# A change to a kernel

A Trainium2 kernel in raw Bass. Each change is traced through the code before it is run; then its result is given, and at the end why.

## The inputs

From the reference program:

~~~python
D_MODEL = 1024
BATCH = 1
SEQ = 256
DEPTH = 2
F32 = jnp.float32
EPS = 1e-6
NEG = -1e30
FORCE = 1e9
D_MIX = D_MODEL
D_LRU = D_MIX // 4
D_ATT = D_MIX // 2
D_CONV = D_MIX - D_LRU - D_ATT
LRU_BLOCKS = 4
LRU_BW = D_LRU // LRU_BLOCKS
LRU_CONV_W = 4
LRU_C = 8.0
HEAD_DIM = 64
N_HEADS = D_ATT // HEAD_DIM
N_KV = 2
GQA = N_HEADS // N_KV
KV_W = N_KV * HEAD_DIM
ROPE_THETA = 10000.0
CMP_LEN = 32
CMP_STRIDE = 16
CMP_HID = 256
SLC_LEN = 64
SLC_TOPN = 16
WINDOW = 512
Q_BLOCK = 128
CONV_K = 31
MOE_GROUPS = 4
MOE_EXPERTS = 4
MOE_TOPK = 2
MOE_HID = 512
IN_SIZES = [D_LRU, D_LRU, D_ATT, KV_W, KV_W, KV_W, KV_W, KV_W, KV_W, 3 * N_HEADS, 2 * D_CONV]
IN_COLS = sum(IN_SIZES)
kernel_name = 'hybrid_rglru_nsa_conformer_hmoe_adaln'
~~~

The reference program's inputs, by name, type and shape:

~~~text
x: float32 [1, 256, 1024]
c: float32 [1, 1024]
positions: int32 [1, 256]
ada_w: float32 [2, 1024, 6144]
ada_b: float32 [2, 6144]
norm1_g: float32 [2, 1024]
norm2_g: float32 [2, 1024]
w_in: float32 [2, 1024, 2328]
lru_conv_w: float32 [2, 4, 256]
lru_conv_b: float32 [2, 256]
lru_wa: float32 [2, 4, 64, 64]
lru_ba: float32 [2, 256]
lru_wx: float32 [2, 4, 64, 64]
lru_bx: float32 [2, 256]
lru_lambda: float32 [2, 256]
cmp_k_w1: float32 [2, 2048, 256]
cmp_k_w2: float32 [2, 256, 64]
cmp_v_w1: float32 [2, 2048, 256]
cmp_v_w2: float32 [2, 256, 64]
cmp_pos_k: float32 [2, 32, 64]
cmp_pos_v: float32 [2, 32, 64]
cnv_dw_w: float32 [2, 31, 256]
cnv_dw_b: float32 [2, 256]
cnv_ln_g: float32 [2, 256]
cnv_ln_b: float32 [2, 256]
out_norm_g: float32 [2, 1024]
w_out: float32 [2, 1024, 1024]
moe_rg_w: float32 [2, 1024, 4]
moe_rg_b: float32 [2, 4]
moe_re_w: float32 [2, 4, 1024, 4]
moe_re_b: float32 [2, 4, 4]
moe_w_gate: float32 [2, 4, 4, 1024, 512]
moe_w_up: float32 [2, 4, 4, 1024, 512]
moe_w_down: float32 [2, 4, 4, 512, 1024]
final_norm_g: float32 [1024]
~~~

## The kernel

This version passes the check below. Parts that the changes do not touch are left out, as marked.

~~~python
import numpy as np
import concourse.bass as bass
from concourse import mybir
from contextlib import ExitStack
P = 128
D = 1024
S = 256
TT = S // P
L = 2
KD = D // P
D_LRU, D_ATT, D_CONV = 256, 512, 256
HD, NH, NKV = 64, 8, 2
GQA = NH // NKV
CMP_LEN, CMP_STRIDE, CMP_HID = 32, 16, 256
NCMP = (S - CMP_LEN) // CMP_STRIDE + 1
LRU_W, CONV_K = 4, 31
NG, NE, FH = 4, 4, 512
EPS = 1e-6
NEG = -1e30
THETA = 10000.0
# ... lines 21 to 27 stand in the diff
def layout(fields):
    at, out = 0, {}
# ... lines 30 to 57 left out
    put("iota", np.tile(p + 1, (P, 1)))
# ... lines 59 to 85 left out
class Waits:
    def __init__(self):
        self.n, self.turn, self.per, self.start = {}, None, {}, {}
    def __call__(self, name, by=1):
        self.n[name] = self.n.get(name, 0) + by
        return self.now(name)
    def now(self, name):
        if self.turn is None:
            return self.n[name]
        return self.turn * self.per[name] + self.n[name]
    def loop(self, turn, per):
        self.turn, self.per, self.start = turn, per, dict(self.n)
    def end(self, turns):
        for name, n in self.n.items():
            if n != self.start.get(name, 0):
# ... lines 101 to 119 stand in the diff
def place(l, name):
# ... lines 121 to 127 stand in the diff
        def sb(name, shape, dt=f32):
            return ctx.enter_context(nc.sbuf_tensor(name, shape, dt))
        def sems(names, prefix=""):
            return {n: ctx.enter_context(nc.semaphore(prefix + n)) for n in names}
# ... lines 132 to 134 left out
        x = sb("x", [P, TT, D])
        xn = sb("xn", [P, TT, D])
        hT = sb("hT", [P, KD, S])
# ... lines 138 to 144 stand in the diff
        sc = sb("sc", [P, KD])
        stat = sb("stat", [P, 8])
# ... lines 147 to 153 left out
        vwin = sb("vwin", [P, TT, P + 3 * NH])
        gates = sb("gates", [P, TT, NH, 3])
# ... lines 156 to 164 stand in the diff
        mx = sb("mx", [P, NH, 4])
        sums = sb("sums", [P, TT, 3, NH])
        coef = sb("coef", [P, TT, 3, NH])
        cmx = sb("cmx", [P, NH])
        we = sb("we", [P, TT, NE])
        rt = sb("rt", [P, 256])
        flag = sb("flag", [1, 2], i32)
        sel = sb("sel", [P, TT, P])
        selT = sb("selT", [P, TT, P])
        wslot = sb("wslot", [P, NE])
        gcur = sb("gcur", [P, 8])
# ... lines 176 to 184 stand in the diff
        otmp = hT[:, 6:8, :].rearrange("p a b -> p (a b)")
        scmp = hT[:, 4, 0:NH * NCMP]
# ... lines 187 to 197 left out
        bank = [ctx.enter_context(nc.psum_tensor(f"bank{i}", [P, 512], f32)) for i in range(8)]
        opsum = bank[6:8]
        q = sems(SEMS + PASS_SEMS)
        second = [sems(PASS_SEMS, f"second{l}_") for l in range(L)]
        loaded = [ctx.enter_context(nc.semaphore(f"loaded{i}")) for i in range(NSLOT)]
        loaded2 = [[ctx.enter_context(nc.semaphore(f"second{l}_loaded{i}")) for i in range(3)] for l in range(L)]
        def C(name, rows=P):
            return const[:rows, CONST[name][0]:CONST[name][1]]
        def W(l, name):
            return param[l][:, PARAM[name][0]:PARAM[name][1]]
        def abank(k):
            return bank[(k - 1) % 3]
        def dbank(k):
            return bank[3 + (k - 1) % 3]
        ident, ones = C("ident"), C("ones")
# ... lines 213 to 216 left out
        def k3(ap, k):
            return ap.rearrange("p (k n) -> p k n", k=k)
# ... lines 219 to 225 stand in the diff
                return m[name], value
            return m[name], turn * TURNS[name] + (value - back * TURNS[name])
        @block.tensor
        def _(pe):
            n = Waits()
            mm = nc.tensor.matmul
# ... lines 232 to 239 left out
            def proj_tok(b, l, name, c0, width):
                w = k3(slot_of(l, name)[:, :], KD) if name != "win" else \
                    k3(slot_of(l, name)[:, 0:KD * (C_WIN[1] - C_WIN[0])], KD)
                for t in range(TT):
                    for k in range(KD):
                        last = mm(b[:, t * width:(t + 1) * width], hT[:, k, t * P:(t + 1) * P],
                                  w[:, k, c0:c0 + width], start=(k == 0), stop=(k == KD - 1))
                return last
# ... lines 248 to 265 stand in the diff
                for k in range(KD):
                    last = mm(b[:, k:k + 1], acc[:, (6 * l + part) % 3, k:D:KD], ones[:, 0:1], start=True, stop=True)
                last.then_inc(q["dve_full"], 1)
            def mod_row(part, l):
                pe.wait_ge(q["acc_ready"], n("acc_ready"))
                pe.wait_ge(q["bias_row"], n("bias_row", 16))
                for h in range(2):
                    b = act_job("row", l, part, h)
# ... lines 274 to 280 stand in the diff
                for j in range(KD // 2):
                    b = act_job("hT", l, norm, j) if j % 2 == 0 else dve_job("hT", l, norm, j)
# ... lines 283 to 286 left out
                    last.then_inc(q["act_full" if j % 2 == 0 else "dve_full"], 1)
# ... lines 288 to 293 left out
            def attention(l, t):
# ... lines 295 to 306 left out
                for i in range(NH + 3):
# ... lines 308 to 315 left out
                        nc.tensor.transpose(b[0:NH * NCMP, 0:P], scmp, ident).then_inc(q["act_full"], 1)
                    if 2 <= i < NH + 2:
                        h = i - 2
                        key = ("pT", (l * TT + t) * NH + h)
# ... lines 320 to 338 left out
                b = dve_job("ocmp", l, t)
# ... lines 340 to 417 stand in the diff
            mod_cols(0, 0)
            mod_cols(0, 1)
            for l in range(L):
                rows_to_hT(l, 0)
                arrived(l, "conv")
                for h in range(2):
                    last = proj_ch(act_job("conv", l, h), l, "conv", h * D_CONV, 2).then_inc(q["act_full"], 1)
# ... lines 425 to 546 left out
                last.then_inc(q["dve_full"], 1)
# ... lines 548 to 550 left out
                mm(b[:, 0:NG], C("tri"), oh[:, 0, :], start=True, stop=True)
                mm(b[:, NG:2 * NG], ones, oh[:, 0, :], start=True, stop=False)
# ... lines 553 to 573 stand in the diff
            A = nc.scalar.activation
            def step(ins):
                return ins.then_inc(q["act_steps"], 1)
            def own():
# ... lines 578 to 586 stand in the diff
            def row_roots():
# ... lines 588 to 591 left out
                A(stat[:, 2:4], stat[:, 0:2], ACT.Sqrt, bias=C("eps"), scale=1.0 / D).then_inc(q["norm_root"], 1)
            def rows_to_hT(norm):
                act.wait_ge(q["modcols"], n("modcols"))
                for j in (0, 2):
                    b = full()
                    for i in range(2):
                        k = 2 * j + i
# ... lines 599 to 632 stand in the diff
            A(sinT[:, :], arena[:, 0:S], ACT.Sin)
            A(cosT[:, :], arena[:, S:2 * S], ACT.Sin).then_inc(q["trig"], 1)
            act.wait_ge(q["lam_a"], n("lam_a"))
            A(ltmp[:, :, 2:4], ltmp[:, :, 0:2], ACT.Exp, scale=-1.0).then_inc(q["lam_e"], 1)
            act.wait_ge(q["lam_w"], n("lam_w"))
            A(ltmp[:, :, 8:10], ltmp[:, :, 4:6], ACT.Ln).then_inc(q["lam_ln"], 1)
            act.wait_ge(q["consts"], 16 * (1 + L))
# ... lines 640 to 646 stand in the diff
                b = full()
                A(cth, b[:, :], ACT.Tanh, scale=0.5).then_inc(q["act_free"], 1)
                evac(xlp[:, :, LRU_W - 1:])
                b = full()
                A(glg, b[:, :], ACT.Gelu_apprx_tanh).then_inc(q["act_free"], 1)
# ... lines 652 to 656 left out
                for i, dst in enumerate((thr, thi)):
                    b = full()
                    for ct in range(2):
                        last = A(dst[:, ct, :], b[:, ct * S:(ct + 1) * S], ACT.Tanh,
                                 bias=lamb[:, l, 2 + 2 * i + ct:3 + 2 * i + ct], scale=0.5)
# ... lines 662 to 665 left out
                for ct in range(2):
                    last = A(tv[:, ct, :], thr[:, ct, :], ACT.Tanh, bias=lamb[:, l, ct:ct + 1],
                             scale=lamb[:, l, ct:ct + 1])
# ... lines 669 to 677 left out
                A(crs, b[:, 0:S], ACT.Sqrt, bias=C("eps"), scale=1.0 / D_CONV).then_inc(q["act_free"], 1)
                b = full()
                A(lrs, b[:, 0:S], ACT.Sqrt, bias=C("eps"), scale=1.0 / D_LRU).then_inc(q["act_free"], 1)
# ... lines 681 to 683 left out
                for ct in range(2):
                    last = A(cacc[:, ct, :], cacc[:, ct, :], ACT.Silu, bias=W(l, "lnb")[:, ct:ct + 1],
                             scale=W(l, "lng")[:, ct:ct + 1])
# ... lines 687 to 692 stand in the diff
                      ACT.Gelu_apprx_tanh).then_inc(q["act_free"], 1)
                evac(kcmp[:, :], NKV * NCMP)
                evac(grow[:, 0:CH])
                evac(grow[:, CH:D])
                for t in range(TT):
                    w = (t + 1) * P
                    act.wait_ge(q["cmp_s"], n("cmp_s"))
                    A(scmp, scmp, ACT.Exp, scale=HD ** -0.5).then_inc(q["cmp_p"], 1)
# ... lines 701 to 715 left out
                for t in range(TT):
# ... lines 717 to 723 stand in the diff
                evac(grow[:, 0:CH])
                evac(grow[:, CH:D])
                act.wait_ge(q["lg_ready"], n("lg_ready"))
# ... lines 727 to 741 stand in the diff
            row_roots()
        @block.vector
        def _(vec):
            n = Waits()
            made = Waits()
            V = nc.vector
            def step(ins, name="dve_steps"):
                made(name)
                return ins.then_inc(q[name], 1)
            def own(name="dve_steps"):
                vec.wait_ge(q[name], made.now(name))
            def do(ins, name="dve_steps"):
                step(ins, name)
                own(name)
            def wait_drained(*key):
# ... lines 757 to 763 stand in the diff
                return V.tensor_scalar(out_, in_, s1, s2, op0, op1)
            def halves(ap):
                return ap.rearrange("p (a b) -> p a b", a=2)
            def modulation(part):
                for h in range(2):
                    name = "ada" + str(2 * part + h)
                    s, before = place(0, name)
                    vec.wait_ge(loaded[s], 16 * (before + 1))
                    w = k3(ring[s][:, :], KD)
                    dst = acc[:, part, h * CH:(h + 1) * CH]
# ... lines 774 to 832 left out
                        do(V.tensor_copy(pT[(i - 2) % 3][:, 0:2 * w], b[:, 0:2 * w]), "dve_free")
# ... lines 834 to 843 left out
                do(V.tensor_tensor(heads(oatt[t]), heads(b[:, :]), weight(0), ALU.mult), "dve_free")
# ... lines 845 to 850 left out
            gsel, own1 = rt[:, 58:60], rt[:, 158:160]
            def select_tokens():
                do(ts(gcur[:, 1:3], gsel, gcur[:, 0:1], None, ALU.is_equal))
                do(V.tensor_tensor(gcur[:, 3:5], gcur[:, 1:3], own1, ALU.mult))
# ... lines 855 to 897 stand in the diff
                for t in range(TT):
                    for h in range(2):
                        b = full()
                        dst = x[:, t, h * CH:(h + 1) * CH]
                        step(V.tensor_tensor(dst, b[:, :], dst, ALU.add), "dve_free")
                vec.wait_ge(m["dve_free"], made.now("dve_free"))
            def credits(m):
                vec.sem_inc(m["dve_free"], 3)
# ... lines 906 to 912 stand in the diff
            vec.wait_ge(q["consts"], 16 * (1 + L))
# ... lines 914 to 954 left out
            for l in range(L):
# ... lines 956 to 961 stand in the diff
                cw = W(l, "ccw").rearrange("p (a b) -> p a b", a=2)
                for j in range(CONV_K):
                    for ct in range(2):
                        if j:
                            vec.wait_ge(q["dve_steps"], made.now("dve_steps") - 1 + (j == CONV_K - 1 and ct))
# ... lines 967 to 1069 left out
                        do(V.tensor_tensor(ropa, b[:, :], grow[:, h * CH:(h + 1) * CH], ALU.mult), "dve_free")
# ... lines 1071 to 1126 left out
                do(V.memset(gcur[:, 0:1], 0.0))
                select_tokens()
# ... lines 1129 to 1134 stand in the diff
                    moe_pass(q, n, made, l, "loop")
                    n.end(NG)
                    made.end(NG)
                more = vec.value_load(flag[0:1, 0:1], min_val=0, max_val=1)
                with vec.If(more > 0):
                    m2, made2 = second[l], Waits()
                    credits(m2)
                    made2("dve_free", 3)
                    def do2(ins, name="dve_steps"):
                        ins.then_inc(m2[name], 1)
                        vec.wait_ge(m2[name], made2(name))
                    do2(V.tensor_copy(gcur[:, 0:1], rt[:, 169:170]))
                    do2(ts(own1, own1, -float(P), None, ALU.add))
                    do2(ts(gcur[:, 1:3], gsel, gcur[:, 0:1], None, ALU.is_equal))
                    do2(V.tensor_tensor(gcur[:, 3:5], gcur[:, 1:3], own1, ALU.mult))
# ... lines 1150 to 1156 stand in the diff
            do(V.reciprocal(stat[:, 4:6], stat[:, 2:4]))
            for t in range(TT):
# ... lines 1159 to 1161 left out
        def _(pool):
            made = Waits()
            made("acc_ready", 2)
            def do(ins, name="pool_steps"):
                ins.then_inc(q[name], 1)
                pool.wait_ge(q[name], made(name))
            def modulation(l, part, names, last_use):
                pool.wait_ge(*last_use)
                for h, (ring_l, name) in enumerate(names):
                    s, before = place(ring_l, name)
# ... lines 1172 to 1191 left out
                                   sem_at(q, written["cols", l, 3 + part]))
        @block.sync
        def _(sync):
# ... lines 1195 to 1225 left out
            first, rest = GROUP[:NSLOT], GROUP[NSLOT:]
            for l in range(L):
                head = HEADS[l]
                for i, name in enumerate(head):
                    if l == 0 and i < 2:
                        continue
# ... lines 1232 to 1257 stand in the diff
                            sync.wait_ge(*sem_at(second[l], used["second", l, GROUP[j - 3]]))
                        load_expert(l, name, g2, loaded2[l][j % 3])
                    for name in GROUP[-3:]:
                        sync.wait_ge(*sem_at(second[l], used["second", l, name]))
            for t in range(TT):
                sync.wait_ge(q["out_ready"], t + 1)
                sync.dma_start(out[0, t * P:(t + 1) * P, :], xn[:, t, :]).then_inc(q["stored"], 16)
# ... lines 1265 to 1324 left out
~~~

## The check

Each version is built for the chip and then run in the instruction-level simulator with its race detector on. The run must end, and the outputs must be finite and agree with the reference within bounds. A version can fail by a data race, a semaphore race, a deadlock, NaN or inf, wrong values, a read of memory that it has not written, or a refusal by the build. The simulator fills memory that was never written with NaN and refuses most reads of bytes that still belong to an earlier tile.

## Change 1, to the kernel above

~~~diff
--- before.py
+++ after.py
@@ -21,7 +21,9 @@
 LP = CMP_LEN * HD // P
 CH = 512
 SLOT = 4096
-NSLOT = 6
+NSLOT = 4
+QT = SLOT // 4
+NQ = 3
 NC6 = 6 * D
 IN_COLS = 2328
 C_CONV, C_LRU, C_Q, C_KV, C_WIN = (1816, 2328), (0, 512), (512, 1024), (1024, 1536), (1536, 1816)
@@ -101,19 +103,23 @@
                 assert n - self.start.get(name, 0) == self.per[name], (name, n - self.start.get(name, 0))
                 self.n[name] += (turns - 1) * self.per[name]
         self.turn = None
-PASS_SEMS = ("act_full", "act_free", "dve_full", "dve_free", "dve_steps", "sel_ready", "hidT_read", "ys_ready")
-TURNS = {"act_full": 1 + 2 * NE, "act_free": 1 + 2 * NE, "dve_full": 4 + NE + 4, "dve_free": 4 + NE + 4,
-         "dve_steps": 2 + 4 + 1, "sel_ready": 1, "hidT_read": NE, "ys_ready": 1}
+PASS_SEMS = ("act_full", "act_free", "dve_full", "dve_free", "dve_steps", "sel_ready", "ys_ready", "hi_ready",
+             "lo_ready", "split_free", "operand_hi", "xg_ready")
+TURNS = {"act_full": 2, "act_free": NE + 2, "dve_full": 2 + NE + 1 + 4, "dve_free": 2 + NE + NE + 1 + 4,
+         "dve_steps": 6, "sel_ready": 1, "ys_ready": 1, "hi_ready": 4 * 3 * NE, "lo_ready": 4 * 3 * NE,
+         "split_free": 4 * 3 * NE, "operand_hi": NE + 1, "xg_ready": 1}
+TURNS["act_jobs"], TURNS["dve_jobs"] = TURNS["act_free"], TURNS["dve_free"]
 SEMS = ("consts", "c_in", "x_in", "sc_ready", "bias_row", "acc_ready", "acc_read", "modcols", "norm_root", "xn_ready",
         "conv_sum", "conv_sq", "conv_sd", "conv_ln", "conv_silu", "conv_sq2", "lru_conv", "lru_at", "lru_q",
         "lru_root", "lru_sq", "rope_ready", "gate_th", "cmp_s", "cmp_p", "s_ready", "p_ready", "pT_read",
         "o_free", "att_ss", "att_root", "att_n", "y_ready", "lg_ready", "lg_exp", "top_d", "top_exp",
         "routed", "lam_a", "lam_e", "lam_w", "lam_ln", "angle", "trig", "x_done", "act_steps", "gain_in",
         "out_ready", "stored", "pool_steps")
-OWN = ("ada4", "conv", "lru", "q", "kv", "ada5", "win", "cmpk", "cmpv", "ada6", "ada7", "ada8", "ada9", "ada10",
+OWN = ("conv", "lru", "q", "ada4", "kv", "win", "ada5", "ada6", "cmpk", "cmpv", "ada7", "ada8", "ada9", "ada10",
        "ada11")
 HEADS = [(("ada0", "ada1", "ada2", "ada3") if l == 0 else ()) + OWN +
          (("next0", "next1", "out0", "out1", "next2", "next3") if l < L - 1 else ("out0", "out1")) for l in range(L)]
+GATHER = ((0, 1, 2), (3, 4, 5), (6, 7))
 GROUP = ("g0", "u0", "g1", "u1", "d0", "g2", "u2", "d1", "g3", "u3", "d2", "d3")
 BEFORE = [sum(len(HEADS[i]) + NG * len(GROUP) for i in range(l)) for l in range(L)]
 TURN = len(GROUP) // NSLOT
@@ -121,7 +127,7 @@
     c = BEFORE[l] + (HEADS[l].index(name) if name in HEADS[l] else len(HEADS[l]) + GROUP.index(name))
     return c % NSLOT, c // NSLOT
 def build(nc, d, out):
-    f32, i32 = mybir.dt.float32, mybir.dt.int32
+    f32, i32, f32r = mybir.dt.float32, mybir.dt.int32, mybir.dt.float32r
     ALU, ACT, X = mybir.AluOpType, mybir.ActivationFunctionType, mybir.AxisListType.X
     ctx = ExitStack()
     with ctx:
@@ -138,7 +144,6 @@
         yT = sb("yT", [P, KD, S])
         acc = sb("acc", [P, 3, D])
         grow = sb("grow", [P, D])
-        brow = sb("brow", [1, D])
         cols = sb("cols", [P, 4, KD])
         amul = sb("amul", [P, 2, KD])
         scin = sb("scin", [P, KD])
@@ -156,9 +161,13 @@
         hidc = sb("hidc", [P, 2, 2, NKV * NCMP])
         kcmp = sb("kcmp", [P, NKV * NCMP])
         vcmp = sb("vcmp", [NCMP, NKV, HD])
-        vblk = sb("vblk", [NH * NCMP, NH, HD])
         xlp = sb("xlp", [P, 2, LRU_W - 1 + S])
         vp = sb("vp", [P, 2, CONV_K - 1 + S])
+        vblk = vp[:, :, :].rearrange("p a b -> p (a b)")[0:NH * NCMP, 0:NH * HD].rearrange("p (h e) -> p h e", h=NH)
+        wh = [sb(f"wh{i}", [P, QT], f32r) for i in range(NQ)]
+        wl = [sb(f"wl{i}", [P, QT], f32r) for i in range(NQ)]
+        xgh, xgl = (sb(name, [P, KD, P], f32r) for name in ("xgh", "xgl"))
+        hidTh, hidTl = ([sb(f"{name}{i}", [P, FH], f32r) for i in range(2)] for name in ("hidTh", "hidTl"))
         cacc = sb("cacc", [P, 2, S])
         lamb = sb("lamb", [P, L, 6])
         ltmp = sb("ltmp", [P, L, 12])
@@ -176,9 +185,9 @@
         arena = sb("arena", [P, 3072])
         silu = [arena[:, 0:512], arena[:, 512:1024]]
         hid = [arena[:, 1024:1536], arena[:, 1536:2048]]
-        hidT = [arena[:, 2048:2560], arena[:, 2560:3072]]
+        xg = arena[:, 2048:3072].rearrange("p (k c) -> p k c", c=P)
         ys = raw[:, 0:4, :].rearrange("p a b -> p (a b)")
-        xg = yT[:, 0:4, :].rearrange("p a (b c) -> p (a b) c", c=P)
+        brow = {2: xn[0:1, 1, :], 5: arena[0:1, 2 * D:3 * D]}
         sp = [arena[:, 512 * i:512 * (i + 1)] for i in range(3)]
         pT = [arena[:, 1536 + 512 * i:2048 + 512 * i] for i in range(3)]
         oatt = [hT[:, 2 * t:2 * t + 2, :].rearrange("p a b -> p (a b)") for t in range(TT)]
@@ -219,7 +228,7 @@
         def slot_of(l, name):
             return ring[place(l, name)[0]]
         block = ctx.enter_context(nc.Block())
-        written, drained, used = {}, {}, {}
+        written, drained, used, bank_of = {}, {}, {}, {}
         def sem_at(m, mark, turn=None, back=0):
             name, value = mark
             if turn is None:
@@ -248,18 +257,22 @@
             def arrived(l, name):
                 s, before = place(l, name)
                 pe.wait_ge(loaded[s], 16 * (before + 1))
-            def act_job(*key):
-                pe.wait_ge(q["act_free"], n("act_free"))
-                k = n.n["act_free"]
-                written[key], drained[key] = ("act_full", k), ("act_free", k + 3)
-                return abank(k)
-            def dve_job(*key):
-                pe.wait_ge(q["dve_free"], n("dve_free"))
-                k = n.n["dve_free"]
-                written[key], drained[key] = ("dve_full", k), ("dve_free", k + 3)
-                return dbank(k)
-            def wait_drained(*key):
-                pe.wait_ge(*sem_at(q, drained[key]))
+            def job(which, key, m, n, signalled):
+                full, free = which + "_full", which + "_free"
+                pe.wait_ge(m[free], n(free))
+                if signalled:
+                    n(full)
+                    written[key] = full, n.n[full]
+                k = n.n[free]
+                drained[key] = free, k + 3
+                bank_of[key] = abank(k) if which == "act" else dbank(k)
+                return bank_of[key]
+            def act_job(*key, m=q, n=n, signalled=True):
+                return job("act", key, m, n, signalled)
+            def dve_job(*key, m=q, n=n, signalled=True):
+                return job("dve", key, m, n, signalled)
+            def wait_drained(*key, m=q, n=n):
+                pe.wait_ge(*sem_at(m, drained[key], n.turn))
             def mod_cols(l, part):
                 b = dve_job("cols", l, part)
                 pe.wait_ge(q["acc_ready"], n("acc_ready"))
@@ -274,7 +287,7 @@
                     last = mm(b[:, :], ones, acc[:, (6 * l + part) % 3, h * CH:(h + 1) * CH], start=True, stop=False)
                     if h:
                         last.then_inc(q["acc_read"], 1)
-                    last = mm(b[:, :], C("ones", 1), brow[0:1, h * CH:(h + 1) * CH], start=False, stop=True)
+                    last = mm(b[:, :], C("ones", 1), brow[part][:, h * CH:(h + 1) * CH], start=False, stop=True)
                     last.then_inc(q["act_full"], 1)
             def rows_to_hT(l, norm):
                 pe.wait_ge(q["xn_ready"], n("xn_ready"))
@@ -340,78 +353,84 @@
                 wait_drained("pcT", l, t)
                 mm(b[:, :], pcT[0:NH * NCMP, :], vblk[:, :, :].rearrange("p a b -> p (a b)"),
                    start=True, stop=True).then_inc(q["dve_full"], 1)
-            def moe_pass(m, n, l, kind, wait_chunk):
-                def act_job(*key):
-                    pe.wait_ge(m["act_free"], n("act_free"))
-                    k = n.n["act_free"]
-                    key = (kind, l) + key
-                    written[key], drained[key] = ("act_full", k), ("act_free", k + 3)
-                    return abank(k)
-                def dve_job(*key):
-                    pe.wait_ge(m["dve_free"], n("dve_free"))
-                    k = n.n["dve_free"]
-                    key = (kind, l) + key
-                    written[key], drained[key] = ("dve_full", k), ("dve_free", k + 3)
-                    return dbank(k)
-                def wait_drained(*key):
-                    pe.wait_ge(*sem_at(m, drained[(kind, l) + key], n.turn))
+            def gather(m, n, l, kind):
                 pe.wait_ge(m["sel_ready"], n("sel_ready"))
-                b = dve_job("weights")
-                for t in range(TT):
-                    last = mm(b[:, 0:NE], sel[:, t, :], we[:, t, :], start=(t == 0), stop=(t == TT - 1))
-                last.then_inc(m["dve_full"], 1)
-                b = dve_job("selT")
-                for t in range(TT):
-                    last = nc.tensor.transpose(b[:, t * P:(t + 1) * P], sel[:, t, :], ident)
-                last.then_inc(m["dve_full"], 1)
-                for ks in ((0, 1, 2, 3), (4, 5), (6, 7)):
-                    b = act_job("gather", 0) if ks[0] == 0 else dve_job("gather", ks[0])
+                for ks in GATHER:
+                    ring_of, name = (dve_job, "dve_full") if ks is GATHER[-1] else (act_job, "act_full")
+                    b = ring_of(kind, l, "gather", ks[0], m=m, n=n)
                     for i, k in enumerate(ks):
                         for t in range(TT):
                             last = mm(b[:, i * P:(i + 1) * P], xn[:, t, k:D:KD], sel[:, t, :],
                                       start=(t == 0), stop=(t == TT - 1))
-                    last.then_inc(m["act_full" if ks[0] == 0 else "dve_full"], 1)
-                wait_drained("gather", 0)
-                wait_drained("gather", 6)
-                def up(e):
-                    for c in "gu":
-                        b = act_job("g", e) if c == "g" else dve_job("u", e)
-                        wait_chunk(c + str(e))
-                        w = k3(slot_of(l, c + str(e))[:, :], KD)
-                        for k in range(KD):
-                            last = mm(b[:, :], xg[:, k, :], w[:, k, :], start=(k == 0), stop=(k == KD - 1))
-                        last.then_inc(m["act_full" if c == "g" else "dve_full"], 1)
-                        used[kind, l, c + str(e)] = written[kind, l, c, e]
-                def down(e):
-                    b = act_job("hidT", e)
-                    wait_drained("u", e)
+                    last.then_inc(m[name], 1)
+            def moe_pass(m, n, l, kind):
+                def adrain(*key, signalled=True):
+                    return act_job(kind, l, *key, m=m, n=n, signalled=signalled)
+                def vdrain(*key, signalled=True):
+                    return dve_job(kind, l, *key, m=m, n=n, signalled=signalled)
+                def selection():
+                    b = vdrain("weights")
+                    for t in range(TT):
+                        last = mm(b[:, 0:NE], sel[:, t, :], we[:, t, :], start=(t == 0), stop=(t == TT - 1))
+                    last.then_inc(m["dve_full"], 1)
+                    b = vdrain("selT")
+                    for t in range(TT):
+                        last = nc.tensor.transpose(b[:, t * P:(t + 1) * P], sel[:, t, :], ident)
+                    last.then_inc(m["dve_full"], 1)
+                def quarter(products):
+                    i = n.n.get("hi_ready", 0) % NQ
+                    pe.wait_ge(m["hi_ready"], n("hi_ready"))
+                    for w, part in ((wh[i], 0), (wh[i], 1), (wl[i], 0)):
+                        if w is wl[i]:
+                            pe.wait_ge(m["lo_ready"], n("lo_ready"))
+                        for dst, left, c, start, stop in products:
+                            last = mm(dst, left[part], w[:, c:c + CH], start=start and w is wh[i] and part == 0,
+                                      stop=stop and w is wl[i])
+                    last.then_inc(m["split_free"], 1)
+                    n("split_free")
+                def up(c, e):
+                    b = (adrain if c == "g" else vdrain)(c, e, signalled=False)
+                    for i in range(4):
+                        quarter([(b[:, :], (xgh[:, k, :], xgl[:, k, :]), (k % 2) * CH, k == 0, k == KD - 1)
+                                 for k in (2 * i, 2 * i + 1)])
+                    written[kind, l, c, e] = ("split_free", n.n["split_free"] + NQ)
+                def transpose(e):
+                    b = vdrain("hidT", e)
+                    wait_drained(kind, l, "u", e, m=m, n=n)
                     for j in range(FH // P):
                         last = nc.tensor.transpose(b[:, j * P:(j + 1) * P], hid[e % 2][:, j:FH:FH // P], ident)
-                    last.then_inc(m["act_full"], 1)
-                    wait_drained("hidT", e)
-                    wait_chunk("d" + str(e))
-                    w = k3(slot_of(l, "d" + str(e))[:, :], FH // P)
-                    for h in range(2):
-                        for j in range(FH // P):
-                            last = mm(opsum[h][:, :], hidT[e % 2][:, j * P:(j + 1) * P], w[:, j, h * CH:(h + 1) * CH],
-                                      start=(e == 0 and j == 0), stop=(e == NE - 1 and j == FH // P - 1))
-                    last.then_inc(m["hidT_read"], 1)
-                    hidT_reads[0] += 1
-                    used[kind, l, "d" + str(e)] = ("hidT_read", hidT_reads[0])
-                hidT_reads = [n.n.get("hidT_read", 0)]
-                up(0)
-                up(1)
+                    last.then_inc(m["dve_full"], 1)
+                def down(e):
+                    wait_drained(kind, l, "hidT", e, m=m, n=n)
+                    for j in range(FH // P):
+                        left = tuple(part[e % 2][:, j * P:(j + 1) * P] for part in (hidTh, hidTl))
+                        quarter([(opsum[h][:, :], left, h * CH, e == 0 and j == 0, e == NE - 1 and j == FH // P - 1)
+                                 for h in range(2)])
+                    written[kind, l, "d", e] = ("split_free", n.n["split_free"] + NQ)
+                pe.wait_ge(m["xg_ready"], n("xg_ready"))
+                up("g", 0)
+                up("u", 0)
+                selection()
+                up("g", 1)
+                transpose(0)
+                up("u", 1)
                 down(0)
-                up(2)
+                up("g", 2)
+                transpose(1)
+                up("u", 2)
                 down(1)
-                up(3)
+                up("g", 3)
+                transpose(2)
+                up("u", 3)
                 down(2)
+                transpose(3)
+                if kind == "loop":
+                    gather(m, n, l, kind)
                 down(3)
-                n.n["hidT_read"] = hidT_reads[0]
                 pe.wait_ge(m["ys_ready"], n("ys_ready"))
                 for t in range(TT):
                     for h in range(2):
-                        b = dve_job("scatter", t, h)
+                        b = vdrain("scatter", t, h)
                         mm(b[:, :], selT[:, t, :], ys[:, h * CH:(h + 1) * CH], start=True, stop=True)\
                             .then_inc(m["dve_full"], 1)
             pe.wait_ge(q["consts"], 16 * (1 + L))
@@ -553,21 +572,17 @@
                 mm(b[:, NG:2 * NG], C("tri"), oh[:, 1, :], start=False, stop=True)
                 mm(b[:, 2 * NG:3 * NG], ones, oh[:, 0, :], start=True, stop=False)
                 mm(b[:, 2 * NG:3 * NG], ones, oh[:, 1, :], start=False, stop=True).then_inc(q["dve_full"], 1)
-                def wait_chunk(name):
-                    s, before = place(l, name)
-                    pe.wait_ge(loaded[s], n.turn * (16 * TURN) + 16 * (before + 1))
+                gather(q, n, l, "first")
                 with pe.Fori(0, NG) as g:
                     n.loop(g, TURNS)
-                    moe_pass(q, n, l, "loop", wait_chunk)
+                    moe_pass(q, n, l, "loop")
                     n.end(NG)
-                n("sel_ready")
                 pe.wait_ge(q["routed"], l + 1)
                 full = pe.value_load(flag[0:1, 0:1], min_val=0, max_val=1)
                 with pe.If(full > 0):
-                    def wait_chunk2(name):
-                        j = GROUP.index(name)
-                        pe.wait_ge(loaded2[l][j % 3], 16 * (j // 3 + 1))
-                    moe_pass(second[l], Waits(), l, "second", wait_chunk2)
+                    n2 = Waits()
+                    gather(second[l], n2, l, "second")
+                    moe_pass(second[l], n2, l, "second")
         @block.scalar
         def _(act):
             n = Waits()
@@ -578,9 +593,9 @@
                 act.wait_ge(q["act_steps"], n("act_steps"))
             def full():
                 act.wait_ge(q["act_full"], n("act_full"))
-                return abank(n.n["act_full"])
+                return abank(n("act_jobs"))
             def own_drain():
-                act.wait_ge(q["act_free"], n.n["act_full"] + 3)
+                act.wait_ge(q["act_free"], n.n["act_jobs"] + 3)
             def evac(dst, src_cols=512, rows=P):
                 b = full()
                 return A(dst, b[0:rows, 0:src_cols], ACT.Copy).then_inc(q["act_free"], 1)
@@ -599,34 +614,62 @@
                         last = A(hT[:, k, :], b[:, i * S:(i + 1) * S], ACT.Identity,
                                  bias=cols[:, 2 * norm, k:k + 1], scale=amul[:, norm, k:k + 1])
                     last.then_inc(q["act_free"], 1)
-            def moe_pass(m, n, l, kind):
-                def full():
+            def gather(m, n, l, kind, between=lambda: None):
+                for ks in GATHER[:-1]:
                     act.wait_ge(m["act_full"], n("act_full"))
-                    return abank(n.n["act_full"])
-                b = full()
-                for k in range(4):
-                    last = A(xg[:, k, :], b[:, k * P:(k + 1) * P], ACT.Identity,
-                             bias=cols[:, 2, k:k + 1], scale=amul[:, 1, k:k + 1])
-                last.then_inc(m["act_free"], 1)
+                    n("act_jobs")
+                    b = abank(n.n["act_jobs"])
+                    for i, k in enumerate(ks):
+                        last = A(xg[:, k, :], b[:, i * P:(i + 1) * P], ACT.Identity,
+                                 bias=cols[:, 2, k:k + 1], scale=amul[:, 1, k:k + 1])
+                    last.then_inc(m["act_free"], 1)
+                between()
+                act.wait_ge(*sem_at(m, drained[kind, l, "gather", 3], n.turn))
+                act.wait_ge(*sem_at(m, drained[kind, l, "gather", 6], n.turn))
+                A(xgh[:, :, :], xg, ACT.Copy).then_inc(m["operand_hi"], 1)
+            def moe_pass(m, n, l, kind, wait_chunk):
+                made = [0]
+                def split(quarters):
+                    for c in range(made[0], made[0] + quarters):
+                        name, i = GROUP[c // 4], c % 4
+                        if i == 0:
+                            wait_chunk(name)
+                        act.wait_ge(m["split_free"], n("split_free"))
+                        A(wh[c % NQ][:, :], slot_of(l, name)[:, i * QT:(i + 1) * QT], ACT.Copy)\
+                            .then_inc(m["hi_ready"], 1)
+                    made[0] += quarters
                 def gate(e):
                     if e >= 2 or kind == "loop":
                         act.wait_ge(*sem_at(m, drained[kind, l, "u", (e - 2) % NE], n.turn, int(e < 2)))
-                    b = full()
-                    A(silu[e % 2], b[:, :], ACT.Silu).then_inc(m["act_free"], 1)
+                    act.wait_ge(*sem_at(m, written[kind, l, "g", e], n.turn))
+                    n("act_jobs")
+                    A(silu[e % 2], bank_of[kind, l, "g", e][:, :], ACT.Silu).then_inc(m["act_free"], 1)
                 def hidden(e):
-                    b = full()
-                    A(hidT[e % 2], b[:, :], ACT.Copy).then_inc(m["act_free"], 1)
+                    act.wait_ge(*sem_at(m, written[kind, l, "hidT", e], n.turn))
+                    A(hidTh[e % 2][:, :], bank_of[kind, l, "hidT", e][:, :], ACT.Copy).then_inc(m["operand_hi"], 1)
+                split(7)
                 gate(0)
+                split(8)
                 gate(1)
                 hidden(0)
+                split(12)
                 gate(2)
                 hidden(1)
+                split(12)
                 gate(3)
                 hidden(2)
+                split(8)
                 hidden(3)
+                if kind == "loop":
+                    gather(m, n, l, kind, between=lambda: split(1))
+                else:
+                    split(1)
             def credits(m):
                 act.sem_inc(m["act_free"], 3)
+            def split_credits(m):
+                act.sem_inc(m["split_free"], NQ)
             credits(q)
+            split_credits(q)
             act.wait_ge(q["c_in"], 16)
             A(sc[:, :], scin[:, :], ACT.Silu).then_inc(q["sc_ready"], 1)
             act.wait_ge(q["angle"], n("angle"))
@@ -640,7 +683,6 @@
             for l in range(L):
                 if l:
                     act.wait_ge(q["x_done"], n("x_done"))
-                act.dma_start(brow[:, :], d["ada_b"][l:l + 1, 2 * D:3 * D]).then_inc(q["bias_row"], 16)
                 row_roots()
                 rows_to_hT(0)
                 evac(cu)
@@ -687,6 +729,8 @@
                 last.then_inc(q["conv_silu"], 1)
                 b = full()
                 A(crs2, b[:, 0:S], ACT.Sqrt, bias=C("eps"), scale=1.0 / D_CONV).then_inc(q["act_free"], 1)
+                act.wait_ge(q["y_ready"], 2 * l + 1)
+                act.dma_start(brow[2], d["ada_b"][l:l + 1, 2 * D:3 * D]).then_inc(q["bias_row"], 16)
                 for kv in range(2):
                     b = full()
                     A(hidc[:, kv, :, :], b[:, 0:64].rearrange("p (a b) -> p a b", a=2)[:, :, 0:NKV * NCMP],
@@ -717,7 +761,7 @@
                     act.wait_ge(q["att_ss"], n("att_ss"))
                     A(astat[:, t, 1:2], astat[:, t, 0:1], ACT.Sqrt, bias=C("eps"), scale=1.0 / D_ATT)\
                         .then_inc(q["att_root"], 1)
-                act.dma_start(brow[:, :], d["ada_b"][l:l + 1, 5 * D:6 * D]).then_inc(q["bias_row"], 16)
+                act.dma_start(brow[5], d["ada_b"][l:l + 1, 5 * D:6 * D]).then_inc(q["bias_row"], 16)
                 act.wait_ge(q["x_done"], n("x_done"))
                 row_roots()
                 rows_to_hT(1)
@@ -727,15 +771,25 @@
                 A(rt[:, 60:68], rt[:, 50:58], ACT.Exp).then_inc(q["lg_exp"], 1)
                 act.wait_ge(q["top_d"], n("top_d"))
                 A(rt[:, 142:144], rt[:, 140:142], ACT.Exp).then_inc(q["top_exp"], 1)
+                def wait_chunk(name):
+                    s, before = place(l, name)
+                    act.wait_ge(loaded[s], n.turn * (16 * TURN) + 16 * (before + 1))
+                def wait_chunk2(name):
+                    j = GROUP.index(name)
+                    act.wait_ge(loaded2[l][j % 3], 16 * (j // 3 + 1))
+                gather(q, n, l, "first")
                 with act.Fori(0, NG) as g:
                     n.loop(g, TURNS)
-                    moe_pass(q, n, l, "loop")
+                    moe_pass(q, n, l, "loop", wait_chunk)
                     n.end(NG)
                 act.wait_ge(q["routed"], l + 1)
                 more = act.value_load(flag[0:1, 0:1], min_val=0, max_val=1)
                 with act.If(more > 0):
+                    n2 = Waits()
                     credits(second[l])
-                    moe_pass(second[l], Waits(), l, "second")
+                    split_credits(second[l])
+                    gather(second[l], n2, l, "second")
+                    moe_pass(second[l], n2, l, "second", wait_chunk2)
             act.wait_ge(*sem_at(q, written["cols", L - 1, 4]))
             act.dma_start(acc[:, 1, :], d["final_norm_g"]).then_inc(q["gain_in"], 16)
             act.wait_ge(q["x_done"], n("x_done"))
@@ -757,7 +811,7 @@
                 vec.wait_ge(*sem_at(q, drained[key]))
             def full():
                 vec.wait_ge(q["dve_full"], n("dve_full"))
-                return dbank(n.n["dve_full"])
+                return dbank(n("dve_jobs"))
             def wait(name):
                 vec.wait_ge(q[name], n(name))
             def ts(out_, in_, s1, s2, op0, op1=ALU.bypass):
@@ -855,43 +909,85 @@
                 for t in range(TT):
                     do(ts(sel[:, t, :], C("iota"), gcur[:, 3 + t:4 + t], None, ALU.is_equal),
                        "sel_ready" if t == TT - 1 else "dve_steps")
-            def moe_pass(m, n, made, l, kind):
+            def maker(m, n, made):
+                def full():
+                    vec.wait_ge(m["dve_full"], n("dve_full"))
+                    n("dve_jobs")
+                    return dbank(n.n["dve_jobs"])
                 def step(ins, name="dve_steps"):
                     made(name)
                     return ins.then_inc(m[name], 1)
                 def do(ins, name="dve_steps"):
                     step(ins, name)
                     vec.wait_ge(m[name], made.now(name))
-                def full():
-                    vec.wait_ge(m["dve_full"], n("dve_full"))
-                    return dbank(n.n["dve_full"])
-                b = full()
-                step(V.tensor_copy(wslot[:, :], b[:, 0:NE]), "dve_free")
-                b = full()
-                step(V.tensor_copy(selT[:, :, :], b[:, 0:TT * P].rearrange("p (a b) -> p a b", a=2)), "dve_free")
-                for k0 in (4, 6):
-                    b = full()
-                    for i in range(2):
-                        k = k0 + i
-                        ins = ts(xg[:, k, :], b[:, i * P:(i + 1) * P], amul[:, 1, k:k + 1],
-                                 cols[:, 2, k:k + 1], ALU.mult, ALU.add)
-                        step(ins, "dve_free" if i else "dve_steps")
-                vec.wait_ge(m["dve_free"], made.now("dve_free"))
-                for e in range(NE):
+                return full, step, do
+            def gather(m, n, made, l, kind, between=lambda: None):
+                full, step, do = maker(m, n, made)
+                b = full()
+                for i, k in enumerate(GATHER[-1]):
+                    step(ts(xg[:, k, :], b[:, i * P:(i + 1) * P], amul[:, 1, k:k + 1], cols[:, 2, k:k + 1],
+                            ALU.mult, ALU.add), "dve_free" if i else "dve_steps")
+                between()
+                vec.wait_ge(m["operand_hi"], n("operand_hi"))
+                step(V.tensor_tensor(xgl[:, :, :], xg, xgh[:, :, :], ALU.subtract), "xg_ready")
+            def moe_pass(m, n, made, l, kind):
+                full, step, do = maker(m, n, made)
+                done = [0]
+                def rest(quarters):
+                    for c in range(done[0], done[0] + quarters):
+                        name, i = GROUP[c // 4], c % 4
+                        vec.wait_ge(m["hi_ready"], n("hi_ready"))
+                        step(V.tensor_tensor(wl[c % NQ][:, :], slot_of(l, name)[:, i * QT:(i + 1) * QT],
+                                             wh[c % NQ][:, :], ALU.subtract), "lo_ready")
+                        if i == 3:
+                            used[kind, l, name] = ("lo_ready", made.n["lo_ready"])
+                    done[0] += quarters
+                def hidden(e):
                     vec.wait_ge(*sem_at(m, drained[kind, l, "g", e], n.turn))
-                    b = full()
+                    vec.wait_ge(*sem_at(m, written[kind, l, "u", e], n.turn))
+                    n("dve_jobs")
+                    b = bank_of[kind, l, "u", e]
                     if e >= 2 or kind == "loop":
                         vec.wait_ge(*sem_at(m, written[kind, l, "hidT", (e - 2) % NE], n.turn, int(e < 2)))
                     step(V.scalar_tensor_tensor(hid[e % 2], b[:, :], wslot[:, e:e + 1], silu[e % 2],
                                                 ALU.mult, ALU.mult), "dve_free")
-                    if e == 1 and kind == "loop":
-                        do(ts(gcur[:, 0:1], gcur[:, 0:1], 1.0, None, ALU.add))
-                        do(ts(gcur[:, 1:3], gsel, gcur[:, 0:1], None, ALU.is_equal))
-                        do(V.tensor_tensor(gcur[:, 3:5], gcur[:, 1:3], own1, ALU.mult))
-                        for t in range(TT):
-                            step(ts(sel[:, t, :], C("iota"), gcur[:, 3 + t:4 + t], None, ALU.is_equal),
-                                 "sel_ready" if t == TT - 1 else "dve_steps")
-                vec.wait_ge(*sem_at(m, used[kind, l, "d" + str(NE - 1)], n.turn))
+                def hidden_rest(e):
+                    b = full()
+                    vec.wait_ge(m["operand_hi"], n("operand_hi"))
+                    step(V.tensor_tensor(hidTl[e % 2][:, :], b[:, :], hidTh[e % 2][:, :], ALU.subtract), "dve_free")
+                rest(11)
+                b = full()
+                step(V.tensor_copy(wslot[:, :], b[:, 0:NE]), "dve_free")
+                b = full()
+                step(V.tensor_copy(selT[:, :, :], b[:, 0:TT * P].rearrange("p (a b) -> p a b", a=2)), "dve_free")
+                vec.wait_ge(m["dve_free"], made.now("dve_free"))
+                hidden(0)
+                rest(4)
+                hidden_rest(0)
+                rest(4)
+                hidden(1)
+                if kind == "loop":
+                    do(ts(gcur[:, 0:1], gcur[:, 0:1], 1.0, None, ALU.add))
+                    do(ts(gcur[:, 1:3], gsel, gcur[:, 0:1], None, ALU.is_equal))
+                    do(V.tensor_tensor(gcur[:, 3:5], gcur[:, 1:3], own1, ALU.mult))
+                    for t in range(TT):
+                        step(ts(sel[:, t, :], C("iota"), gcur[:, 3 + t:4 + t], None, ALU.is_equal),
+                             "sel_ready" if t == TT - 1 else "dve_steps")
+                rest(8)
+                hidden_rest(1)
+                rest(4)
+                hidden(2)
+                rest(8)
+                hidden_rest(2)
+                rest(4)
+                hidden(3)
+                rest(4)
+                hidden_rest(3)
+                if kind == "loop":
+                    gather(m, n, made, l, kind, between=lambda: rest(1))
+                else:
+                    rest(1)
+                vec.wait_ge(*sem_at(m, written[kind, l, "d", NE - 1], n.turn))
                 for h in range(2):
                     step(V.tensor_tensor(ys[:, h * CH:(h + 1) * CH], opsum[h][:, :],
                                          grow[:, h * CH:(h + 1) * CH], ALU.mult), "ys_ready" if h else "dve_steps")
@@ -906,7 +1002,6 @@
             credits(q)
             made("dve_free", 3)
             step(V.memset(xlp[:, :, 0:LRU_W - 1], 0.0))
-            step(V.memset(vp[:, :, 0:CONV_K - 1], 0.0))
             wait("sc_ready")
             modulation(0)
             vec.wait_ge(q["x_in"], 32)
@@ -956,6 +1051,7 @@
                 if l:
                     normalize_rows()
                 rows_to_hT(0)
+                do(V.memset(vp[:, :, 0:CONV_K - 1], 0.0))
                 wait_drained("conv", l, 1)
                 do(ts(csq, cth, 0.5, 0.5, ALU.mult, ALU.add))
                 do(V.tensor_tensor(vp[:, :, CONV_K - 1:], cu, csq, ALU.mult))
@@ -1129,6 +1225,7 @@
                 wait_drained("row", l, 5, 1)
                 if l < L - 1:
                     gain_cols(l + 1, 0, "n1g")
+                gather(q, n, made, l, "first")
                 with vec.Fori(0, NG) as g:
                     n.loop(g, TURNS)
                     made.loop(g, TURNS)
@@ -1150,7 +1247,9 @@
                     for t in range(TT):
                         do2(ts(sel[:, t, :], C("iota"), gcur[:, 3 + t:4 + t], None, ALU.is_equal),
                             "sel_ready" if t == TT - 1 else "dve_steps")
-                    moe_pass(m2, Waits(), made2, l, "second")
+                    n2 = Waits()
+                    gather(m2, n2, made2, l, "second")
+                    moe_pass(m2, n2, made2, l, "second")
                 do(V.memset(gcur[:, 0:1], 0.0), "x_done")
             wait("norm_root")
             vec.wait_ge(q["gain_in"], 16)
@@ -1232,26 +1331,26 @@
                     if i >= NSLOT:
                         sync.wait_ge(*sem_at(q, used["head", l, head[i - NSLOT]]))
                     elif l:
-                        sync.wait_ge(*sem_at(q, used["loop", l - 1, rest[i]], NG - 1))
+                        sync.wait_ge(*sem_at(q, used["loop", l - 1, GROUP[i - NSLOT]], NG - 1))
                     load(l, name)
                 for i, name in enumerate(first):
                     sync.wait_ge(*sem_at(q, used["head", l, head[i - NSLOT]]))
                     load_expert(l, name, 0, loaded[place(l, name)[0]])
                 with sync.Fori(0, NG - 1) as g:
-                    for name, last in zip(rest, first):
+                    for name, last in zip(rest, GROUP):
                         sync.wait_ge(*sem_at(q, used["loop", l, last], g))
                         load_expert(l, name, g, loaded[place(l, name)[0]])
-                    for name, last in zip(first, rest):
+                    for name, last in zip(first, GROUP[-NSLOT:]):
                         sync.wait_ge(*sem_at(q, used["loop", l, last], g))
                         load_expert(l, name, g + 1, loaded[place(l, name)[0]])
-                for name, last in zip(rest, first):
+                for name, last in zip(rest, GROUP):
                     sync.wait_ge(*sem_at(q, used["loop", l, last], NG - 1))
                     load_expert(l, name, NG - 1, loaded[place(l, name)[0]])
                 sync.wait_ge(q["routed"], l + 1)
                 full = sync.value_load(flag[0:1, 0:1], min_val=0, max_val=1)
                 with sync.If(full > 0):
                     g2 = sync.value_load(flag[0:1, 1:2], min_val=0, max_val=NG - 1)
-                    for name in rest:
+                    for name in GROUP[-NSLOT:]:
                         sync.wait_ge(*sem_at(q, used["loop", l, name], NG - 1))
                     for j, name in enumerate(GROUP):
                         if j >= 3:
~~~

### Trace

1. Hunks in order.
- Constants: NSLOT 6 to 4; QT=1024, NQ=3.
- PASS_SEMS/TURNS: new hi_ready, lo_ready, split_free, operand_hi, xg_ready, and counters act_jobs, dve_jobs. OWN reordered; GATHER added.
- build: f32r; brow and vblk lose their own buffers; wh, wl, xgh, xgl, hidTh, hidTl added; hidT leaves arena; xg moves to arena[2048:3072]; brow[2] in xn, brow[5] in arena.
- PE: one `job` helper separating job number from full-count; `gather` split out; weights used in quarters; selection moved behind up("u", 0).
- ACT: job counter, gather, split, gate, hidden; brow DMAs moved.
- DVE: maker, gather, rest, hidden, hidden_rest; vp memset per layer.
- Sync: slot-release lists for 4 slots.

2. Ring slots. HEADS[0] has 4+15+6=25 entries and the loops 48, so BEFORE[1]=73. A turn has 12 chunks and 12%4=0, so slots repeat each turn, with 16*TURN=48 increments per slot. `zip(rest, GROUP)` replaces GROUP[j] with GROUP[j+4], the same slot; `zip(first, GROUP[-NSLOT:])` does so across turns. The release is lo_ready at i==3; DVE waited hi_ready for that quarter, so ACT's read is over too. Second pass: name j waits for j-3, later than the slot's occupant j-4, and the first three wait for GROUP[-4:]. This closes.

3. Quarter contents. A g/u slot is 8 k by 512, so quarter i holds k=2i and 2i+1, and `(k % 2) * CH` selects them. A d slot is 4 j by 1024, and `h * CH` selects the half. Products are (hi,wh), (lo,wh), (hi,wl); start occurs only on wh part 0 of the first k, stop on wl of the last. Both operands are f32r, written as f32r by ACT and DVE in SBUF. Correct arithmetic.

4. Are wh/wl reused too early? ACT writes quarter c after split_free c+1 with 3 credits, so PE has finished c-3, and PE had waited lo_ready for it. Slot index: 48%3=0, so PE's `n.n.get("hi_ready", 0) % NQ` agrees with `c % NQ` in every turn and layer. For the second pass, ACT's gather waits on PE matmuls issued after the loop; MATMULs complete in program order, as the Trainium skill's TensorE page states. No overlap.

5. Counts per turn. PE: act_free 4+2=6; dve_free 2+4+4+1+4=15; full counts 2 and 11; quarters 48. ACT splits 7+8+12+12+8+1=48. DVE rests 11+4+4+8+4+8+4+4+1=48; dve_free 2+4+4+1+4=15; dve_steps 1+4+1=6; operand_hi 4+1=5. All match TURNS, so the asserts hold.

6. Aliases. brow[5] and xg share bytes; ACT's `evac(grow[:, CH:D])` waits for the last row matmul before gather, and DVE has `wait_drained("row", l, 5, 1)`. vblk over vp is 512 of 572 elements; vp is re-zeroed per layer. Where vblk itself is filled stands in omitted lines, so that point stays open. SBUF growth is 40960-38912=2048 bytes; the total cannot be formed.

7. Do both engines agree on which bank each DVE job uses? Let B be the job count before a turn. PE order: `up("u", 0)` calls vdrain first, so u0 is job B+1; `selection()` makes weights B+2 and selT B+3; then hidT0 B+4, u1 B+5, hidT1 B+6, u2 B+7, hidT2 B+8, u3 B+9, hidT3 B+10, gather B+11, scatter B+12 to B+15.
DVE: after `rest(11)`, `b = full()` does `n("dve_jobs")` and returns `dbank(n.n["dve_jobs"])`. No DVE job of this turn was counted before it, so weights are taken from dbank(B+1). The next full() takes selT from dbank(B+2). Only then does hidden(0) count B+3, with its true bank from bank_of.

8. Could B differ between engines by one and cancel this? Both count each earlier job once, and hidden_rest(0) uses full() as B+4, exactly PE's hidT0 job; u1, hidT1 and the rest agree through B+15. An offset curing the first two would break hidT0 and the other later jobs whose bank comes from full(). Since 15%3=0, the mismatch repeats in the first, middle and last turn. The second pass starts at B=0 on both sides with the same order, so it has it too.

9. What is read? wslot receives columns 0:4 of bank B+1, that is the u0 projection sums, in place of the expert weights. selT receives columns 0:256 of bank B+2: four weight columns and otherwise old contents from earlier jobs. `V.scalar_tensor_tensor(hid[e % 2], b[:, :], wslot[:, e:e + 1], ...)` then scales each expert by a wrong factor, and `selT[:, t, :]` scatters ys into x with a wrong matrix. first_mm clears bits, not data, as the PSUM page of the Trainium skill says, so the old columns are readable finite numbers from earlier jobs.

10. Does a race come first? The weights copy waits for dve_full from the weights matmul; PE completes in order, so u0 is finished, and the read of bank B+1 is ordered. The selT copy reads B+2 after its matmul. dve_free rises in another order too: weights gives B+4, selT B+5, hidden(0) B+6, while `wait_drained(kind, l, "u", 0)` asks only B+4. Does transpose(0) overrun hidden(0)? Before it, up("g", 1) consumes quarters 8 to 11, and quarter 11 waits for its lo_ready, made by DVE's `rest(4)` after hidden(0); DVE is strict FIFO. Thus hid[0] is written and bank B+1 drained. u1 reuses bank B+2 only at dve_free B+5, after the selT copy. No overlap appears.

11. Deadlock? ACT's split of 7 to 14 needs quarter 11 done, which needs lo for 11, which DVE makes after hidden(0), which needs gate(0), already issued. hidden(0) on ACT needs transpose(0), which follows quarter 11. Later, splits 15-26 need quarter 23, whose lo lies in rest(8) after hidden_rest(0) and hidden(1), both fed by gate(1) and hidden(0), issued earlier. At the end ACT's split 47 comes after gather's evacuations, and PE issues gather before down(3). No cycle.

12. Weighing. The bank mismatch for weights and selT is certain on every schedule and in every turn. The open vblk fill and a PSUM read of columns the current job did not write are lesser possibilities. The run should end with finite outputs far from the reference, because both routing weights and scatter matrix are wrong.

Verdict before the run: it gives wrong values (chance of passing: 5 in 100).

### Result

The version failed with a data race.

~~~text
RaceCondition: Single-core race (core 0)
READ(xgl) without proper synchronization with prior op WRITE(xgl) which is DVE instruction #1006, but this READ is only synchronized with DVE instructions through #1005.
Prior Instruction I-6817 : DVE TensorTensor wait:S[operand_hi]>=22 out=[dt.float32r@xgl_set:[[1024, 128], [1, 1024]]] in=[dt.float32@arena_set+2048:[[3072, 128], [1, 1024]], dt.float32r@xgh_set:[[1024, 128], [1, 1024]]] op=AluOpType.subtract  update:S[xg_ready]++1
Current Instruction I-2577 :  PE Matmult out=[dt.float32@bank1_set:[[512, 128], [1, 512]]] in=[dt.float32r@wh0_set:[[1024, 128], [1, 512]], dt.float32r@xgl_set:[[1024, 128], [1, 128]]] start_tensor_calc=False stop_tensor_calc=False tile_size=(128, 128) tile_position=(0, 0) 
~~~

## Trying a fix

PE I-2577 reads xgl in layer 1, without waiting for DVE #1006, which waits operand_hi>=22. Layer 0 makes operand_hi 1 + 4*5 = 21, so 22 is layer 1's "first" gather. Per layer DVE raises xg_ready 1 + NG = 5 times, while PE counts only 4, one per `moe_pass` turn; the last turn's gather is never consumed. Layer 1's turn 0 thus waits 5, already met, instead of 6. The change dropped `n("sel_ready")` after the loop but gave xg_ready no such count. PE must count the unused increment once, after `n.end(NG)`, leaving TURNS intact. Trace steps 7 to 9 also hold: PE runs u0 before weights and selT, yet DVE's full() picks banks B+1 and B+2. Both copies need `bank_of`, with full() kept for counting.

~~~diff
--- before.py
+++ after.py
@@ -578,4 +578,5 @@
                     moe_pass(q, n, l, "loop")
                     n.end(NG)
+                n("xg_ready")
                 pe.wait_ge(q["routed"], l + 1)
                 full = pe.value_load(flag[0:1, 0:1], min_val=0, max_val=1)
@@ -957,7 +958,9 @@
                     step(V.tensor_tensor(hidTl[e % 2][:, :], b[:, :], hidTh[e % 2][:, :], ALU.subtract), "dve_free")
                 rest(11)
-                b = full()
+                full()
+                b = bank_of[kind, l, "weights"]
                 step(V.tensor_copy(wslot[:, :], b[:, 0:NE]), "dve_free")
-                b = full()
+                full()
+                b = bank_of[kind, l, "selT"]
                 step(V.tensor_copy(selT[:, :, :], b[:, 0:TT * P].rearrange("p (a b) -> p a b", a=2)), "dve_free")
                 vec.wait_ge(m["dve_free"], made.now("dve_free"))
~~~

Layer 1 now waits xg_ready 6 to 9, each made before its turn, so no deadlock follows. The two copies read banks B+2 and B+3; u1 and hidT1 reuse these at dve_free B+5 and B+6, after the copies, and hidT0 reuses B+1 behind quarter 11's lo_ready. The counts per turn stay. The main remaining risk is the left-out filling of vblk over vp, which could still give wrong values; a pass is more likely than not. Chance of passing: 77 in 100.

The patched version passed the check.

The run confirms the two hunks together, though no run tested either alone, and the patched version was not run on a chip. `n("xg_ready")` cures the race by waiting for the right signal, and `bank_of` makes both copies read their own jobs. Neither adds a wait, and the split weights, the late selection and the early gather all stay. The second pass starts from its own semaphores and counts, so it needs no such line.

## Why change 1 failed

The rule that a read must be ordered after the write it uses is the one the check enforces. A chip is exposed too: the Trainium skill's architecture page says engines run in parallel and synchronize only through semaphores, so PE may use stale low parts.

The starting kernel had no `xg_ready`: PE waited for the drained gathers inside each `moe_pass`, so no operand signal was left over at the end of a layer.

The second rule concerns banks. A consumer may name a bank by its own running count only while it drains jobs in the order in which the producer took them. Before the change PE took weights and selT ahead of u0, and DVE drained them in that order. The change keeps DVE's draining order but lets PE take u0 first.

The trace in hindsight. Step 5's counts are true but stop short. It counted per turn, concluded "All match TURNS, so the asserts hold", and never totalled what is signalled outside the loop. The assert compares each engine only with `TURNS`, where `"xg_ready": 1` balances, so it cannot show a surplus made before the loop. Carrying both engines' totals into layer 1 would have shown it. Step 1 also omitted the removed `n("sel_ready")`, the line that pointed at surplus signals. PE's new `gather` now consumes that surplus, but nothing did so for `xg_ready`. Its "brow DMAs moved" holds for one of the two only: the DMA into `brow[5]` keeps its place and changes its destination. Step 10 asked about races only for banks and `hid`, not for `xgl`. Step 12's forecast that the run should end with finite outputs was therefore false: the race check stopped it in layer 1.

The bank mismatch of steps 7 to 9 is real in the printed code and would give wrong values in layer 0 already, but the race check stopped the run before any comparison. The patched version mends both faults, so its pass does not show what the mismatch alone would have done. Step 8's "B=0" for the second pass is off by one, because `gather` takes the first DVE job there. PE and DVE both count that job, so the mismatch follows all the same.

To carry over. When a change produces data before a loop and again at the end of every turn, total each semaphore's increments and the consumer's waits over the whole layer and carry both into the next layer. A per-turn balance hides the one surplus signal that lets the next first wait pass early.
